# A change to a kernel

A Trainium2 kernel in raw Bass. Each change is traced through the code before it is run; then its result is given, and at the end why.

## The inputs

From the reference program:

~~~python
D_MODEL = 1024
BATCH = 1
SEQ = 512
DEPTH = 1
CTX_LEN = 256
GRID_W = 64
NORM_EPS = 1e-6
RW_HEAD = 64
RW_HEADS = D_MODEL // RW_HEAD
RW_DIM = RW_HEADS * RW_HEAD
RW_DECAY_LORA = 64
RW_AAA_LORA = 64
RW_GATE_LORA = 128
RW_GN_EPS = 64e-5
RW_COLS = 3 * RW_DIM + 2 * RW_DECAY_LORA + 2 * RW_AAA_LORA + RW_GATE_LORA
RW_SPLITS = (RW_DIM, 2 * RW_DIM, 3 * RW_DIM, 3 * RW_DIM + 2 * RW_DECAY_LORA, 3 * RW_DIM + 2 * RW_DECAY_LORA + 2 * RW_AAA_LORA)
SSM_DIM = 2 * D_MODEL
SSM_HEAD = 64
SSM_HEADS = SSM_DIM // SSM_HEAD
SSM_GROUPS = 4
SSM_HPG = SSM_HEADS // SSM_GROUPS
SSM_STATE = 128
SSM_CONV = 5
SSM_CHUNK = 128
SSM_BC = SSM_GROUPS * SSM_STATE
SSM_CONV_DIM = SSM_DIM + 2 * SSM_BC
SSM_COLS = SSM_DIM + SSM_CONV_DIM + 2 * SSM_HEADS
GATE_COLS = 2 * D_MODEL
N_IN = RW_COLS + SSM_COLS + GATE_COLS
IN_SPLITS = (RW_COLS, RW_COLS + SSM_COLS)
N_EXPERTS = 16
EXPERT_FF = 1024
EC_CAPACITY = 2
F32 = jnp.float32
DEPTH_2 = 2
N_MIXERS = 2
N_HGRN_LAYERS = DEPTH_2 // 2
def setup_inputs(seed=0):
    out = dict(first_inputs(seed))
    for name, value in second_inputs(seed + 1).items():
        if name != "x":
            out[name + "_2"] = value
    return out
def setup_inputs(seed=0):
    import zlib
    import numpy as np
    out = dict(_drawn_inputs(seed))
    spreads = {}
    factors = {'norm2_post': 8.0,
     'rw_w2': 3.039,
     'rw_a0': 3.124,
     'rw_ln_w': 6.165,
     'rw_ln_b': 5.531,
     'ssm_conv_b': 2.825,
     'ssm_d': 4.442,
     'ssm_norm': 4.393,
     'ctx_2': 3.279,
     'norm1_g_2': 4.995,
     'norm2_g_2': 2.816,
     'attn_q_gain_2': 8.0,
     'attn_k_gain_2': 8.0,
     'attn_sink_2': 8.0,
     'hgrn_o_gain_2': 8.0,
     'hgrn_lb_logits_2': 6.599,
     'ffn_conv_b_2': 8.0}
    for name, (base, spread) in spreads.items():
        noise = np.random.default_rng([zlib.crc32(name.encode()), seed]).standard_normal(out[name].shape)
        drawn = base * np.exp(spread * noise) if base else spread * noise
        out[name] = jnp.asarray(drawn.astype(out[name].dtype))
    for name, factor in factors.items():
        out[name] = (out[name] * factor).astype(out[name].dtype)
    return out
~~~

## The kernel

This version passes the check below. Parts that the changes do not touch are left out, as marked.

~~~python
from contextlib import ExitStack
import numpy as np
import concourse.bass as bass
from concourse import mybir
F32 = mybir.dt.float32
F32R = mybir.dt.float32r
ALU = mybir.AluOpType
ACT = mybir.ActivationFunctionType
AX = mybir.AxisListType.X
P = 128
BANK = 512
class Stage(ExitStack):
# ... lines 13 to 15 left out
    def sem(self, name):
        self.sems.append(self.nc.alloc_semaphore(name))
        return self.sems[-1]
# ... lines 19 to 27 left out
LAT, CTX = 512, 256
TOK = LAT + CTX
CH = 128
# ... lines 31 to 34 left out
def rwkv(nc, pt, loras, params, edges, consts, ya):
    w2, a2, g2 = loras
    TILES, LEVELS, RAW = KD, 7, TOK + 3
    ORDER = ((4, 5, 0, 1, 2, 3), (5, 4, 3, 2, 1, 0))
    PIECES = ((0, LAT, 0), (LAT, TOK, 1))
    BA, BR, KA, KR = 0, 24, 40, 64
    with Stage(nc) as ctx:
        def sb(n, shape, dt=F32):
            return ctx.enter_context(nc.sbuf_tensor(f"rw_{n}", shape, dt))
        def sem(n):
            return ctx.sem(f"rw_{n}")
        raw = sb("raw", [P, 3, RAW])
        small = sb("small", [P, 3, TOK])
        rk = sb("rk", [P, 2, TOK])
        val = sb("val", [P, 2, TOK])
        par, col, edge = sb("par", [P, 2, 16]), sb("col", [P, 2, 8]), sb("edge", [P, 8])
        edge_col = sb("edge_col", [P, 4])
        lora_w = sb("lora_w", [P, 2, 3, P])
        ident, blockones, centre = sb("ident", [P, CH]), sb("blockones", [P, CH]), sb("centre", [P, CH])
        tiny = sb("tiny", [P, 4])
        mask_g = sb("mask_g", [P, 2, 4, CH])
        mask_x = sb("mask_x", [P, LEVELS, 3, 64], mybir.dt.uint8)
        keep = sb("keep", [P, 6 * (CH + 1)])
        work = sb("work", [P, 4, 2, 6, CH + 1])
        halves = sb("halves", [P, 2, 2, TOK])
        kk, rstd = sb("kk", [P, TOK]), sb("rstd", [P, TOK])
        bonus = sb("bonus", [P, 2, LAT])
        ar = sb("ar", [P, 2, 6, 2, CH])
# ... lines 63 to 66 left out
        mt, g0 = sb("mt", [P, 4, 2, CH]), sb("g0", [P, 4, 2, CH])
        st, sf = sb("st", [P, 5, 2, CH]), sb("sf", [P, 2, CH])
        fac = sb("fac", [P, 2, 6])
        ys, yq, outp = sb("ys", [P, LAT]), sb("yq", [P, LAT]), sb("outp", [P, LAT])
        edge_raw = mg[:].rearrange("p k n -> p (k n)")[:, 0:3 * RAW].rearrange("p (n t) -> p n t", n=3)
        big = ctx.enter_context(nc.psum_tensor("rw_big", [P, 8, BANK], F32))
        flat = big[:].rearrange("p b n -> p (b n)")
        sig, run, up, down = (work[:, n] for n in range(4))
        aa, keff = halves[:, 0], halves[:, 1]
        bm, km = bk[:, 0], bk[:, 1]
# ... lines 77 to 94 left out
        def bank_ap(n, off, dims):
            return bass.AP(big, n * BANK + off, [[8 * BANK, P]] + dims)
        def slot(kind, d, c, h):
            return kind + d * (12 if kind in (BA, KA) else 8) + 2 * c + h
        T_BANK, X_BANK, XT_BANK, HOP, Y = (0, 1), (2, 3), (4, 5), 6, 7
        UNITS = [(lv, u) for lv in range(LEVELS) for u in range(3)]
# ... lines 101 to 114 stand in the diff
        def shifted_part(s, n, a, b):
            return rk[:, n, a:b] if n < 2 else val[:, s, a:b]
        with nc.Block() as block:
            @block.sync
            def _(sp):
# ... lines 120 to 126 left out
                def tile_weights(i):
                    sp.dma_start(par[:, i % 2], params[i]).then_inc(par_in, 16)
                    for n, w in enumerate((w2, a2, g2)):
                        sp.dma_start(lora_w[:, i % 2, n], w[:, i * P:(i + 1) * P]).then_inc(par_in, 16)
# ... lines 131 to 135 left out
                for i in range(TILES):
                    if i:
                        sp.wait_ge(shifted, i)
# ... lines 139 to 143 left out
                    if i >= 2:
                        sp.wait_ge(out_done, i - 1)
# ... lines 146 to 148 left out
                for i in range(TILES - 2, TILES):
                    sp.wait_ge(out_done, i + 1)
                    sp.dma_start(ya[i], outp[:]).then_inc(stored, 16)
                sp.wait_ge(stored, 16 * TILES)
            @block.gpsimd
            def _(pool):
# ... lines 155 to 161 left out
                def weigh_centre(i):
                    s = i % 2
                    mu = par[:, s, 0:6].rearrange("p (n m) -> p n m", m=2)
                    pool.wait_ge(par_in, 64 * i + 64)
# ... lines 166 to 171 left out
                    for n in range(3):
                        for a, b, o in PIECES[:1 + (n > 0)]:
                            last = pool.tensor_scalar(shifted_part(s, n, a, b), raw[:, n, a + 1 + o:b + 1 + o], col[:, s, n:n + 1], None, ALU.mult)
# ... lines 175 to 185 stand in the diff
                    last.then_inc(eye_done, 1)
                    if i + 1 < TILES:
# ... lines 188 to 190 left out
            def _(dve):
# ... lines 192 to 209 left out
                def shift_step(i, k):
# ... lines 211 to 216 left out
                        dve.drain()
                    out = shifted_part(s, n, a, b)
# ... lines 219 to 235 stand in the diff
                        dve.wait_ge(yr_done, i + 1)
                        dve.tensor_tensor(ys[:], bank(HOP), yq[:], ALU.mult).then_inc(cent_used, 1)
                    elif step == 1:
                        dve.drain()
                        dve.tensor_scalar(ys[:], ys[:], par[:, s, 13:14], par[:, s, 14:15], ALU.mult, ALU.add)
# ... lines 241 to 243 left out
                    elif step == 3:
                        dve.drain()
                        dve.tensor_tensor(ys[:], ys[:], yq[:], ALU.add)
                    else:
                        dve.drain()
# ... lines 249 to 293 stand in the diff
                        for h in range(2):
                            bank_j = bank(2 * d + h)
# ... lines 296 to 323 left out
                def post(i, c, d):
                    k = 2 * c + d
                    n = ORDER[d].index(c)
                    b = bank(2 + k % 4)
                    dve.wait_ge(post_ready, 12 * i + k + 1)
                    if 1 <= n < 5:
                        last = dve.tensor_tensor(mt[:, n - 1, d], b[:, 0:CH], blockones[:], ALU.mult)
                    if c < 4:
                        last = dve.tensor_tensor(ar[:, d, c, 1], b[:, CH:2 * CH], ar[:, d, c, 1], ALU.add)
                    if n < 5:
                        out = g0[:, n - 1, d] if n else st[:, 0, d]
                        last = dve.scalar_tensor_tensor(out, b[:, 2 * CH:3 * CH], fac[:, d, c:c + 1], blockones[:], ALU.mult, ALU.mult)
                    last.then_inc(post_done, 1)
                edges_shift()
# ... lines 338 to 348 stand in the diff
                            dve.tensor_tensor(bonus[:, i % 2], keff[:, 0, 0:LAT], keff[:, 1, 0:LAT], ALU.add)
                        elif c == 1:
                            dve.scalar_tensor_tensor(bonus[:, i % 2], rk[:, 0, 0:LAT], par[:, i % 2, 12:13], bonus[:, i % 2], ALU.mult, ALU.mult).then_inc(bonus_done, 1)
                        if i and c:
                            readout(i - 1, c - 1)
                        elif not c:
                            dve.drain()
                    dve.wait_ge(eye_done, i + 1)
                    for n in range(N_UNITS):
# ... lines 358 to 368 stand in the diff
            def _(act):
                act.wait_ge(edge_shifted, 1)
                act.activation(small[:, 0], small[:, 0], ACT.Tanh)
                act.activation(small[:, 2, 0:LAT], small[:, 2, 0:LAT], ACT.Sigmoid).then_inc(edge_done, 1)
                def y_copy(i):
                    act.wait_ge(y_ready, i + 1)
                    act.copy(ys[:], bank(Y)).then_inc(ys_done, 1)
                def y_square(i):
                    act.wait_ge(cent_ready, i + 1)
                    act.activation(yq[:], bank(HOP), ACT.Square).then_inc(yq_done, 1)
                def y_rstd(i):
                    act.wait_ge(var_ready, i + 1)
# ... lines 381 to 414 stand in the diff
                    if k < 2:
                        count = (4, 2)[k]
# ... lines 417 to 425 left out
                def copy_t(i, n):
# ... lines 427 to 430 left out
                        act.wait_ge(xx_ready, 18 * i + n - 4)
                    act.copy(t1_ap(n % 2, 0, [[4 * CH + w, 2], [CH, 4]] + split(lv)),
# ... lines 433 to 467 stand in the diff
                def outputs(i):
                    pe.wait_ge(hop_done, 4 * i + 4)
                    for c in range(4):
                        for d in range(2):
                            n = ORDER[d].index(c)
                            last = pe.matmul(big[:, Y, c * CH:(c + 1) * CH], st[:, n - 1, d], ar[:, d, c, 1], start=False, stop=c == 3 and d == 1)
                    last.then_inc(y_ready, 1)
                def centred(i):
                    pe.wait_ge(ys_done, i + 1)
                    pe.matmul(bank(HOP), centre[:], ys[:], start=True, stop=True).then_inc(cent_ready, 1)
                def variance(i):
                    pe.wait_ge(yq_done, i + 1)
                    pe.matmul(bank(Y), blockones[:], yq[:], start=True, stop=True).then_inc(var_ready, 1)
                def bonus_gate(i):
                    pe.wait_ge(cent_used, i + 1)
# ... lines 483 to 515 stand in the diff
                        d, c = divmod(k - 2, 6)
                        sources = [ar[:, d, c, 0], bm[:, d, c], km[:, d, c]]
                    for n, src in enumerate(sources):
                        last = pe.transpose(b[:, n * CH:(n + 1) * CH], src, ident[:])
                    last.then_inc(tr_ready, 1)
                def products(i, c):
# ... lines 522 to 529 stand in the diff
                                rows = slice(64 * h, 64 * h + 64)
                                moving = ar[rows, d, c].rearrange("p a n -> p (a n)")[:, 0:width]
                                last = pe.matmul(big[:, 2 * d + h, n * width:(n + 1) * width], src[rows, d, c], moving, start=True, stop=True)
# ... lines 533 to 579 left out
                def value_outputs(i):
                    if i:
                        pe.wait_ge(out_done, i)
# ... lines 583 to 587 left out
                def solve(i, c):
                    if c >= 2:
                        pe.wait_ge(wu_copied, 6 * i + c - 1)
# ... lines 591 to 598 left out
                def apply(i, c):
                    pe.wait_ge(wu_copied, 6 * i + c + 1)
                    for d in range(2):
                        k, n = 2 * c + d, ORDER[d].index(c)
                        b = 2 + k % 4
                        if k >= 4:
                            pe.wait_ge(post_done, 12 * i + k - 3)
# ... lines 606 to 619 left out
                            for m in HALF:
                                last = pe.matmul(big[m[0]:m[1], b, 2 * CH:3 * CH], bkt[:, c, d, 0, m[0]:m[1]], u_all, start=False, stop=True)
# ... lines 622 to 638 stand in the diff
                        if i and c == 2:
                            bonus_gate(i - 1)
# ... lines 641 to 651 left out
                        right(i, n)
                    solve(i, 0)
# ... lines 654 to 660 stand in the diff
                    hop(TILES - 1, n)
                outputs(TILES - 1)
                centred(TILES - 1)
                variance(TILES - 1)
                bonus_gate(TILES - 1)
# ... lines 666 to 670 left out
def ssm(nc, pt, dt_bias, a_log, d_skip, params, consts, u_out):
    with Stage(nc) as ctx:
        def sb(n, shape, dt=F32):
            return ctx.enter_context(nc.sbuf_tensor(f"ss_{n}", shape, dt))
        def sem(n):
            return ctx.sem(f"ss_{n}")
        NG = 4
        ident, tri, ones, one = sb("ident", [P, CH]), sb("tri", [P, 2, CH]), sb("ones", [P, CH]), sb("one", [P, 1])
        ident_r, mask_r = sb("ident_r", [P, CH], F32R), sb("mask_r", [P, 2, 4, CH], F32R)
        bias, alog, skip = sb("bias", [64, 1]), sb("alog", [P, 64]), sb("skip", [P, 32])
        par = sb("par", [P, NG * 6, 8])
# ... lines 682 to 693 left out
        big = ctx.enter_context(nc.psum_tensor("ss_big", [P, 8, 512], F32))
        ROWS_B, INTER, STATE, TR = (4, 5), 6, 7, 7
        DT, DTA, CUM, ECUM, ETOT, WJ, NCUM = range(7)
        ORDER = ([4, 5, 0, 1, 2, 3], [5, 4, 3, 2, 1, 0])
# ... lines 698 to 702 left out
        S = {n: sem(n) for n in names}
# ... lines 704 to 720 left out
        with nc.Block() as block:
            @block.sync
            def _(sp):
                def load_group(g):
# ... lines 725 to 727 left out
                    for a, n, first in ((0, 4, g * 4 + XBC_T), (4, 1, g + XBC_T + 16), (5, 1, g + XBC_T + 20)):
                        sp.dma_start(nat[:, a:a + n, :], pt[first:first + n, :, 0:LAT].rearrange("a p t -> p a t")).then_inc(S["group_in"], 16)
                        sp.dma_start(raw[:, a:a + n, LAT + 4:LAT + 4 + CTX], pt[first:first + n, :, LAT:TOK].rearrange("a p t -> p a t")).then_inc(S["group_in"], 16)
# ... lines 731 to 736 left out
                sp.wait_ge(S["pads"], 1)
# ... lines 738 to 740 left out
                for g in range(NG):
                    if g + 2 < NG:
                        load_group(g + 2)
                    sp.wait_ge(S["out_done"], g + 1)
# ... lines 745 to 749 left out
            def _(dve):
# ... lines 751 to 758 left out
                def silu(g, pair):
                    dve.wait_ge(S["sig_done"], 3 * g + pair + 1)
# ... lines 761 to 763 left out
                dve.drain().then_inc(S["pads"], 1)
# ... lines 765 to 781 left out
                flat = lambda k: kinds[:, k].rearrange("p c d h -> p (c d h)")
# ... lines 783 to 796 left out
                for g in range(NG):
                    more = g + 1 < NG
# ... lines 799 to 839 left out
                    last.then_inc(S["out_done"], 1)
            @block.scalar
            def _(act):
# ... lines 843 to 851 left out
                def gate(g, pair):
# ... lines 853 to 855 left out
                    act.activation(ex_tiles(pair), tiles(g, pair), ACT.Sigmoid).then_inc(S["sig_done"], 1)
# ... lines 857 to 867 left out
                def y_copy(g, k):
                    c = (2, 1, 3, 0)[k]
                    act.wait_ge(S["tmp_used"], 8 * g + 4 + k + 1)
                    act.copy(ys[:, c], big[:, c, :]).then_inc(S["ys_copied"], 1)
# ... lines 872 to 894 left out
                for g in range(NG):
                    more = g + 1 < NG
# ... lines 897 to 926 left out
                    act.activation(ez[:], z[:], ACT.Sigmoid).then_inc(S["z_sig"], 1)
# ... lines 928 to 933 left out
            def _(pool):
                pool.wait_ge(S["kinds_done"], 2)
                for g in range(NG):
                    tok = lambda c: heads(xtok[:, g % 2, 512 * c:512 * c + 512])
                    pool.wait_ge(S["tr_copied"], TURNS * g + 6)
                    for s, (n, d) in enumerate(steps):
# ... lines 940 to 945 left out
                        if s < 4:
                            if 4 * g + s >= 2:
                                pool.wait_ge(S["skip_done"], 4 * g + s - 1)
                            pool.tensor_tensor(heads(xs[:, s % 2]), tok(s), skip[:, GH * g:GH * g + GH].unsqueeze(2).to_broadcast([P, GH, 64]), ALU.mult).then_inc(S["xs_done"], 1)
                        if s == 3:
                            pool.wait_ge(S["tr_copied"], TURNS * g + 7)
                        if n >= 2:
# ... lines 953 to 956 left out
                            for half in range(2):
                                b = 2 * m + half
                                pool.wait_ge(S["exp_done"], b + 1)
                                pool.tensor_tensor(seg[:, b % 4], seg[:, b % 4], cbt[:, g % 2, c].unsqueeze(1).to_broadcast([P, 4, CH]), ALU.mult).then_inc(S["g_done"], 1)
            @block.tensor
            def _(pe):
# ... lines 963 to 1009 left out
                for g in range(NG):
                    more = g + 1 < NG
# ... lines 1012 to 1083 left out
def moe(nc, h_in, router, w1, w3, w2, consts, out):
    KH = KD // 2
    PAIRS = N_EXP // 2
    with Stage(nc) as ctx:
        def sb(n, shape, dt=F32):
            return ctx.enter_context(nc.sbuf_tensor(f"ex_{n}", shape, dt))
        def sem(n):
            return ctx.sem(f"ex_{n}")
# ... lines 1092 to 1111 left out
        big = ctx.enter_context(nc.psum_tensor("ex_big", [P, 8, 512], F32))
        S = {n: ctx.sem(f"ro_{n}") for n in (
            "loaded ht_in logits maxed exped aff_done rows_ready slots_done cols_ready hot_done ht_ready ht_copied ht_split xe_ready xe_copied sel_ready sel_done").split()}
# ... lines 1115 to 1124 left out
        with nc.Block() as block:
# ... lines 1126 to 1146 left out
            def _(pe):
# ... lines 1148 to 1190 left out
                for e in range(N_EXP):
                    par, pair = e % 2, e // 2
# ... lines 1193 to 1234 left out
            def _(act):
# ... lines 1236 to 1246 left out
                for e in range(N_EXP):
                    par, pair = e % 2, e // 2
# ... lines 1249 to 1261 left out
            def _(dve):
# ... lines 1263 to 1317 left out
                for e in range(N_EXP):
                    par, pair = e % 2, e // 2
# ... lines 1320 to 1343 left out
def attention(nc, qkv, sinks, gains, consts, o_out):
# ... lines 1345 to 1355 left out
    with Stage(nc) as ctx:
        def sb(n, shape, dt=F32):
            return ctx.enter_context(nc.sbuf_tensor(f"at_{n}", shape, dt))
        ident, blockones, turn = sb("ident", [P, CH]), sb("blockones", [P, CH]), sb("turn", [P, CH])
# ... lines 1360 to 1364 left out
        sq, rstd = sb("sq", [P, 3, TOK]), sb("rstd", [P, 3, TOK])
# ... lines 1366 to 1368 left out
        st = sb("st", [P, 4, 12])
        o = sb("o", [P, 2, 2, TOK])
        big = ctx.enter_context(nc.psum_tensor("at_big", [P, 8, 512], F32))
        flat = big[:].rearrange("p b n -> p (b n)")
        T_BANK, O_BANK = 6, 7
        S = {n: ctx.sem(f"at_{n}") for n in (
            "first_in const_in eps_done head_in0 head_in1 consts_done squares sums_ready rstd_logs rstd_done vt_copied normed turn_ready cos_done roped shared_done scores maxed exped den_done scaled "
            "pt_ready pt_copied pt_copied_act pv_ready o_copied stored0 stored1").split()}
# ... lines 1377 to 1415 left out
        with nc.Block() as block:
# ... lines 1417 to 1502 left out
            def _(act):
# ... lines 1504 to 1535 left out
                def outputs(s):
                    n = index(s)
                    a, b = pair_of(s)
                    g = n // PAIRS
                    act.wait_ge(S["pv_ready"], n + 1)
                    if g >= 2 and n % PAIRS == 0:
                        act.wait_ge(S[f"stored{g % 2}"], 16 * (g // 2))
                    act.copy(o[:, g % 2, a, b * CH:(b + 1) * CH], big[:, O_BANK, 0:CH]).then_inc(S["o_copied"], 1)
# ... lines 1544 to 1701 left out
        self.hi_done, self.ready, self.used = (ctx.sem(f"{name}_{n}") for n in ("w_hi_done", "w_ready", "w_used"))
# ... lines 1703 to 1721 left out
        tiles = w_hi.shape[1]
# ... lines 1723 to 1750 left out
        def sem(n):
            return ctx.sem(f"{name}_{n}")
# ... lines 1753 to 1759 left out
        rstd = sb("rstd", [P, tokens])
        cpar = sb("cpar", [P, FT, 4])
        mod, bias = sb("mod", [P, 2, 48, 2]), sb("bias", [P, 2, 48])
        gains = sb("gains", [P, 2, KD])
        fac = sb("fac", [P, 4, 2, KD])
        eps, ones = sb("eps", [P, 1]), sb("ones", [P, CH])
        acc = [ctx.enter_context(nc.psum_tensor(f"{name}_acc{b}", [P, 2 * BANK], F32)) for b in range(3)]
        sums = ctx.enter_context(nc.psum_tensor(f"{name}_sums", [P, 2 * BANK], F32))
# ... lines 1768 to 1771 left out
        sq_done = [sem("o_sq"), sem("d_sq")]
        sq_added = [sem("o_added"), sem("d_added")]
        sums_done = [sem("o_sums"), sem("d_sums")]
        rstd_done = [sem("o_rstd"), sem("d_rstd")]
        scaled = [sem("h_scaled"), sem("t_scaled")]
        shifted = [sem("h_shifted"), sem("t_shifted")]
        h_ready = [sem("h_ready"), sem("t_ready")]
        pads, gate_ready, value_ready, gate_done, conv_done, sig_done, value_done = (sem(n) for n in (
            "pads", "gate_ready", "value_ready", "gate_done", "conv_done", "sig_done", "value_done"))
# ... lines 1781 to 1945 left out
                    dve.scalar_tensor_tensor(fac[:, 1, s], mod[:, 0, first["scale"]:first["scale"] + KD, s], 1.0, gains[:, 0], ALU.add, ALU.mult)
                    dve.tensor_copy(fac[:, 2, s], mod[:, 0, GATE2:GATE2 + KD, s])
                    if to_tail:
                        dve.scalar_tensor_tensor(fac[:, 3, s], mod[:, 1, second["scale"]:second["scale"] + KD, s], 1.0, gains[:, 1], ALU.add, ALU.mult)
# ... lines 1950 to 2009 left out
    def __init__(self, ctx, name, count, sq, rstd, sums, ones, eps, on_pe=False):
        self.count, self.sq, self.rstd, self.sums, self.ones, self.eps, self.on_pe = count, sq, rstd, sums, ones, eps, on_pe
# ... lines 2012 to 2047 left out
        act.activation(self.rstd, self.rstd, ACT.Exp, scale=-0.5).then_inc(self.rooted, 1)
# ... lines 2049 to 2059 left out
        def sem(n):
            return ctx.sem(f"{name}_{n}")
# ... lines 2062 to 2071 left out
        rstd = sb("rstd", [P, LAT])
        mod, bias = sb("mod", [P, 48, 2]), sb("bias", [P, 48])
        gains, b_gains = sb("gains", [P, 2, KD]), sb("b_gains", [P, KB])
        fac = sb("fac", [P, 2, KD])
        eps, ones = sb("eps", [P, 1]), sb("ones", [P, CH])
        acc = [ctx.enter_context(nc.psum_tensor(f"{name}_acc{b}", [P, BANK], F32)) for b in range(3)]
        sums = [ctx.enter_context(nc.psum_tensor(f"{name}_sums{b}", [P, BANK], F32)) for b in range(3)]
# ... lines 2079 to 2297 left out
def norm_chain(nc, name, tokens, x_in, x_out, mods, kinds, gain, shift, scale, ones_in, tail, post=None, rows=None):
# ... lines 2299 to 2307 left out
        def sem(n):
            return ctx.sem(f"{name}_{n}")
# ... lines 2310 to 2313 left out
        rstd = sb("rstd", [P, tokens])
        stage = sb("stage", [P, 8, tokens])
        mod, bias = sb("mod", [P, 2, 48, 2]), sb("bias", [P, 2, 48])
        gains, fac = sb("gains", [P, 2, KD]), sb("fac", [P, 2, 2, KD])
        eps, ones = sb("eps", [P, 1]), sb("ones", [P, CH])
        acc = [ctx.enter_context(nc.psum_tensor(f"{name}_acc{b}", [P, 2 * BANK], F32)) for b in range(3)]
        sums = ctx.enter_context(nc.psum_tensor(f"{name}_sums", [P, 2 * BANK], F32))
# ... lines 2321 to 2323 left out
        loaded, consts_done, x_done, scaled, shifted, h_ready, out_free = (sem(n) for n in (
            "loaded", "consts_done", "x_done", "scaled", "shifted", "h_ready", "out_free"))
# ... lines 2326 to 2502 left out
HG = 8
F_T, I_T, Q_T, G_T = 0, 16, 24, 32
HALVES = (64, 32, 16, 8, 4, 2, 1)
def hgrn(nc, hp, lb_logits, gain, consts, out):
    LEVELS = 7
    ORDER = ((4, 5, 0, 1, 2, 3), (5, 4, 3, 2, 1, 0))
    with Stage(nc) as ctx:
        def sb(n, shape, dt=F32):
            return ctx.enter_context(nc.sbuf_tensor(f"hg_{n}", shape, dt))
        def sem(n):
            return ctx.sem(f"hg_{n}")
# ... lines 2514 to 2528 left out
        o, rstd, outp = sb("o", [P, LAT]), sb("rstd", [P, LAT]), sb("outp", [P, LAT])
        big = ctx.enter_context(nc.psum_tensor("hg_big", [P, 8, BANK], F32))
        flat = big[:].rearrange("p b n -> p (b n)")
        SUM, Y = 5, 7
        LEV_F = 2 * 2 * LEVELS * 4 * CH
        const_in, pads, lb_ready, lb_done, span_done = (sem(n) for n in ("const_in", "pads", "lb_ready", "lb_done", "span_done"))
        head_in, v_in = ([sem(f"{n}{s}") for s in range(2)] for n in ("head_in", "v_in"))
        sig_done, ln_done, kq_done = sem("sig_done"), sem("ln_done"), sem("kq_done")
# ... lines 2537 to 2539 left out
        o_ready, o_copied, sum_ready, rstd_done, out_done, stored = (sem(n) for n in ("o_ready", "o_copied", "sum_ready", "rstd_done", "out_done", "stored"))
# ... lines 2541 to 2853 left out
                def outputs(i):
                    pe.wait_ge(st_done, 5 * i + 5)
                    pe.wait_ge(sel_done, PAIRS * i + PAIRS)
                    for c in range(4):
                        dst = big[:, Y, c * CH:(c + 1) * CH]
                        for d in range(2):
                            pe.matmul(dst, state[:, d, ORDER[d].index(c)], qd[:, d, c], start=d == 0, stop=False)
                        last = pe.matmul(dst, vt[:, c], a[:, c], start=False, stop=True)
                    last.then_inc(o_ready, 1)
# ... lines 2863 to 2895 left out
        sem = lambda n: ctx.sem(f"{name}_{n}")
# ... lines 2897 to 2899 left out
        sums = [sb(f"sums{s}", [P, BANK]) for s in range(2)]
# ... lines 2901 to 2979 left out
    keep=np.ones((P,6,CH+1),f); keep[:,:,0]=0
# ... lines 2981 to 3013 left out
    row,q=np.arange(P)[:,None],np.arange(64)[None]
    same=[(row//(2<<k)==q//(1<<k)) for k in range(7)]
# ... lines 3016 to 3025 left out
    def tiles(t, tokens, cols=4):
# ... lines 3027 to 3134 left out
~~~

## The check

Each version is built for the chip and then run in the instruction-level simulator with its race detector on. The run must end, and the outputs must be finite and agree with the reference within bounds. A version can fail by a data race, a semaphore race, a deadlock, NaN or inf, wrong values, a read of memory that it has not written, or a refusal by the build. The simulator fills memory that was never written with NaN and refuses most reads of bytes that still belong to an earlier tile.

## Change 1, to the kernel above

~~~diff
--- before.py
+++ after.py
@@ -101,14 +101,15 @@
         N_UNITS = len(UNITS)
         const_in, edge_in, raw_in, par_in = sem("const_in"), sem("edge_in"), sem("raw_in"), sem("par_in")
         cleared, edge_shifted, edge_done, shifted, centre_done, bonus_done = (sem(n) for n in ("cleared", "edge_shifted", "edge_done", "shifted", "centre_done", "bonus_done"))
-        sq_done, lw_ready, sig_done, la_ready, aa_done = (sem(n) for n in ("sq_done", "lw_ready", "sig_done", "la_ready", "aa_done"))
-        norm_ready, rstd_done, run_ready, decays_done, ops_ready = (sem(n) for n in ("norm_ready", "rstd_done", "run_ready", "decays_done", "ops_ready"))
+        sq_done, piece_ready, piece_done = (sem(n) for n in ("sq_done", "piece_ready", "piece_done"))
+        rstd_done, run_ready, decays_done, ops_ready = (sem(n) for n in ("rstd_done", "run_ready", "decays_done", "ops_ready"))
         g_ready, g_masked, tr_ready, tr_copied, eye_done = (sem(n) for n in ("g_ready", "g_masked", "tr_ready", "tr_copied", "eye_done"))
-        keff_done, km_done = sem("keff_done"), sem("km_done")
         t_ready, t_copied, xx_ready, x_updated = (sem(n) for n in ("t_ready", "t_copied", "xx_ready", "x_updated"))
         pv_ready, pv_copied, wu_ready, wu_copied, post_ready, post_done = (sem(n) for n in ("pv_ready", "pv_copied", "wu_ready", "wu_copied", "post_ready", "post_done"))
         hop_ready, hop_done, y_ready, ys_done, cent_ready, yq_done = (sem(n) for n in ("hop_ready", "hop_done", "y_ready", "ys_done", "cent_ready", "yq_done"))
         var_ready, yr_done, cent_used, bg_ready, out_done, stored = (sem(n) for n in ("var_ready", "yr_done", "cent_used", "bg_ready", "out_done", "stored"))
+        N_PIECES = 8
+        LORA_PIECES = (((0, 0, LAT, 0),), ((0, LAT, TOK, 0), (1, LAT, TOK, CTX)), ((1, 0, LAT, 0),))
         chunks = lambda ap: ap.rearrange("p (c n) -> p c n", n=CH)
         def key_decay(d):
             return (down[:, 0, :, 1:], up[:, 1, :, 0:CH])[d]
@@ -175,11 +176,6 @@
                     last.then_inc(centre_done, 1)
                 weigh_centre(0)
                 for i in range(TILES):
-                    pool.wait_ge(keff_done, i + 1)
-                    for d in range(2):
-                        pool.wait_ge(decays_done, 2 * i + d + 1)
-                        pool.tensor_tensor(km[:, d], chunks(keff[:, d]), key_decay(d), ALU.mult).then_inc(km_done, 1)
-                    pool.drain()
                     pool.wait_ge(ops_ready, 2 * i + 2)
                     for n in range(6):
                         last = pool.tensor_copy(work_ap(n * 8 * CH, [[CH, 8], [1, CH]]), ident[:].unsqueeze(1).to_broadcast([P, 8, CH]))
@@ -219,17 +215,18 @@
                     step = dve.scalar_tensor_tensor(out, raw[:, n, a + 2 * m + o:b + 2 * m + o], par[:, s, 2 * n + m:2 * n + m + 1], out, ALU.mult, ALU.add)
                     if k == 9:
                         step.then_inc(shifted, 1)
-                def hops(i):
-                    for n in range(1, 5):
-                        for d in range(2):
-                            f = fac[:, d, ORDER[d][n]:ORDER[d][n] + 1]
-                            dve.scalar_tensor_tensor(sf[:, d], st[:, n - 1, d], f, g0[:, n - 1, d], ALU.mult, ALU.add)
-                        dve.drain()
-                        dve.wait_ge(hop_ready, 4 * i + n)
-                        for d in range(2):
-                            f = fac[:, d, ORDER[d][n]:ORDER[d][n] + 1]
-                            dve.scalar_tensor_tensor(st[:, n, d], big[:, HOP, (n % 2 * 2 + d) * CH:(n % 2 * 2 + d + 1) * CH], f, sf[:, d], ALU.mult, ALU.add)
-                        dve.drain().then_inc(hop_done, 1)
+                def hop(i, n, between=None):
+                    for d in range(2):
+                        f = fac[:, d, ORDER[d][n]:ORDER[d][n] + 1]
+                        dve.scalar_tensor_tensor(sf[:, d], st[:, n - 1, d], f, g0[:, n - 1, d], ALU.mult, ALU.add)
+                    if between is not None:
+                        between()
+                    dve.drain()
+                    dve.wait_ge(hop_ready, 4 * i + n)
+                    for d in range(2):
+                        f = fac[:, d, ORDER[d][n]:ORDER[d][n] + 1]
+                        dve.scalar_tensor_tensor(st[:, n, d], big[:, HOP, (n % 2 * 2 + d) * CH:(n % 2 * 2 + d + 1) * CH], f, sf[:, d], ALU.mult, ALU.add)
+                    dve.drain().then_inc(hop_done, 1)
                 def readout(i, step):
                     s = i % 2
                     if step == 0:
@@ -249,45 +246,70 @@
                         if i:
                             dve.wait_ge(stored, 16 * i)
                         dve.tensor_tensor(outp[:], bank(Y), ys[:], ALU.mult).then_inc(out_done, 1)
-                def prepare(i):
-                    s = i % 2
+                def pads():
                     dve.memset(sig[:, :, :, 0:1], 0.0)
                     dve.drain()
-                    flat_of = lambda t, d: t[:, d].rearrange("p c n -> p (c n)")
+                def running(i, d):
+                    dve.wait_ge(piece_done, N_PIECES * i + 2 + d)
+                    dve.tensor_tensor_scan(run[:, d].rearrange("p c n -> p (c n)"), keep[:], sig[:, d].rearrange("p c n -> p (c n)"), 0.0, ALU.mult, ALU.add)
+                def centred_run(i, d):
+                    dve.drain()
+                    dve.tensor_tensor(sig[:, d], run[:, d], run[:, d, :, 64:65].to_broadcast([P, 6, CH + 1]), ALU.subtract).then_inc(run_ready, 1)
+                def key_rate(i, d):
+                    dve.wait_ge(piece_done, N_PIECES * i + 5 + d)
+                    dve.tensor_scalar(keff[:, d], aa[:, d], par[:, i % 2, 11:12], col[:, i % 2, 7:8], ALU.mult, ALU.add)
+                def key_rated(d):
+                    if d == 0:
+                        dve.drain()
+                    dve.tensor_tensor(keff[:, d], keff[:, d], rk[:, 1], ALU.mult)
+                def early(i, k):
+                    if k == 0:
+                        pads()
+                    elif k in (3, 5):
+                        running(i, k == 5)
+                    elif k in (6, 7):
+                        centred_run(i, k - 6)
+                    elif k in (8, 9):
+                        key_rate(i, k - 8)
+                    elif k in (10, 11):
+                        key_rated(k - 10)
+                def unit_key(i):
+                    dve.wait_ge(rstd_done, i + 1)
+                    dve.scalar_tensor_tensor(kk[:], rk[:, 1], par[:, i % 2, 10:11], rstd[:], ALU.mult, ALU.mult)
+                def removal(d):
+                    dve.scalar_tensor_tensor(bm[:, d], chunks(kk[:]), -1.0, chunks(aa[:, d]), ALU.mult, ALU.mult)
+                def decayed_key(i, d):
+                    dve.wait_ge(decays_done, 2 * i + d + 1)
+                    dve.tensor_tensor(km[:, d], chunks(keff[:, d]), key_decay(d), ALU.mult)
+                def late(i):
+                    if i:
+                        hop(i - 1, 1, lambda: unit_key(i))
+                        hop(i - 1, 2, lambda: removal(0))
+                        hop(i - 1, 3, lambda: removal(1))
+                        hop(i - 1, 4, lambda: decayed_key(i, 0))
+                    else:
+                        unit_key(i)
+                        dve.drain()
+                        removal(0)
+                        removal(1)
+                        dve.drain()
+                        decayed_key(i, 0)
                     for d in range(2):
-                        dve.wait_ge(sig_done, 2 * i + d + 1)
-                        dve.tensor_tensor_scan(flat_of(run, d), keep[:], flat_of(sig, d), 0.0, ALU.mult, ALU.add)
-                    dve.drain()
-                    for d in range(2):
-                        dve.tensor_tensor(sig[:, d], run[:, d], run[:, d, :, 64:65].to_broadcast([P, 6, CH + 1]), ALU.subtract).then_inc(run_ready, 1)
-                    for d in range(2):
-                        dve.wait_ge(aa_done, 2 * i + d + 1)
-                        dve.tensor_scalar(keff[:, d], aa[:, d], par[:, s, 11:12], col[:, s, 7:8], ALU.mult, ALU.add)
-                    dve.drain()
-                    for d in range(2):
-                        last = dve.tensor_tensor(keff[:, d], keff[:, d], rk[:, 1], ALU.mult)
-                    last.then_inc(keff_done, 1)
-                    dve.wait_ge(rstd_done, i + 1)
-                    dve.scalar_tensor_tensor(kk[:], rk[:, 1], par[:, s, 10:11], rstd[:], ALU.mult, ALU.mult)
-                    dve.drain()
-                    for d in range(2):
-                        dve.scalar_tensor_tensor(bm[:, d], chunks(kk[:]), -1.0, chunks(aa[:, d]), ALU.mult, ALU.mult)
-                    dve.drain()
-                    if i:
-                        dve.wait_ge(y_ready, i)
-                    for d in range(2):
-                        dve.wait_ge(decays_done, 2 * i + d + 1)
                         r_e = (up[:, 0, :, 1:], down[:, 1, :, 0:CH])[d]
                         a_e = (up[:, 0, :, 0:CH], down[:, 1, :, 1:])[d]
+                        if d:
+                            decayed_key(i, 1)
+                        dve.tensor_tensor(bm[:, d], bm[:, d], key_decay(d), ALU.mult)
                         dve.tensor_tensor(ar[:, d, :, 0], chunks(kk[:]), a_e, ALU.mult)
-                        dve.tensor_tensor(ar[:, d, 0:4, 1], chunks(rk[:, 0, 0:LAT]), r_e[:, 0:4], ALU.mult)
                         if d == 0:
                             dve.tensor_tensor(fac[:, 0, 0:3], up[:, 0, 0:3, CH], down[:, 0, 1:4, 0], ALU.mult)
                             dve.tensor_tensor(fac[:, 0, 4:5], up[:, 0, 4, CH:], down[:, 0, 5, 0:1], ALU.mult)
                             dve.tensor_tensor(fac[:, 0, 5:6], up[:, 0, 5, CH:], down[:, 0, 0, 0:1], ALU.mult)
+                            if i:
+                                dve.wait_ge(y_ready, i)
                         else:
                             dve.tensor_tensor(fac[:, 1, 1:6], down[:, 1, 1:6, 0], up[:, 1, 0:5, CH], ALU.mult)
-                        dve.tensor_tensor(bm[:, d], bm[:, d], key_decay(d), ALU.mult).then_inc(ops_ready, 1)
+                        dve.tensor_tensor(ar[:, d, 0:4, 1], chunks(rk[:, 0, 0:LAT]), r_e[:, 0:4], ALU.mult).then_inc(ops_ready, 1)
                 def mask_products(i, c):
                     for d in range(2):
                         dve.wait_ge(g_ready, 12 * i + 2 * c + d + 1)
@@ -338,11 +360,12 @@
                 dve.wait_ge(cleared, 2)
                 for k in range(10):
                     shift_step(0, k)
+                dve.drain()
+                for k in range(12):
+                    early(0, k)
                 for i in range(TILES):
-                    if i:
-                        dve.drain()
-                        hops(i - 1)
-                    prepare(i)
+                    dve.drain()
+                    late(i)
                     for c in range(6):
                         mask_products(i, c)
                         if c == 0:
@@ -358,11 +381,13 @@
                         update(i, n)
                         if i + 1 < TILES and 3 <= n < 13:
                             shift_step(i + 1, n - 3)
-                    for c in range(6):
-                        for d in range(2):
-                            post(i, c, d)
+                    for k in range(12):
+                        post(i, k // 2, k % 2)
+                        if i + 1 < TILES:
+                            early(i + 1, k)
                 dve.drain()
-                hops(TILES - 1)
+                for n in range(1, 5):
+                    hop(TILES - 1, n)
                 for step in range(5):
                     readout(TILES - 1, step)
             @block.scalar
@@ -381,34 +406,32 @@
                     act.activation(yq[:], bank(Y), ACT.Ln, scale=1.0 / 64, bias=tiny[:, 1:2])
                     act.drain()
                     act.activation(yq[:], yq[:], ACT.Exp, scale=-0.5).then_inc(yr_done, 1)
-                def prepare(i):
-                    s = i % 2
+                def key_squares(i):
+                    act.wait_ge(par_in, 64 * i + 64)
                     act.wait_ge(shifted, i + 1)
-                    act.activation(rstd[:], rk[:, 1], ACT.Square, scale=par[:, s, 10:11]).then_inc(sq_done, 1)
-                    act.wait_ge(lw_ready, i + 1)
-                    for d in range(2):
-                        act.activation(sig[:, d, :, 1:], flat[:, 1024 * d:1024 * d + TOK].rearrange("p (c n) -> p c n", n=CH), ACT.Sigmoid,
-                                       bias=par[:, s, 6 + d:7 + d]).then_inc(sig_done, 1)
-                    act.wait_ge(la_ready, i + 1)
-                    for d in range(2):
-                        act.activation(aa[:, d], flat[:, 1024 * d:1024 * d + TOK], ACT.Sigmoid, bias=par[:, s, 8 + d:9 + d]).then_inc(aa_done, 1)
+                    act.activation(rstd[:], rk[:, 1], ACT.Square, scale=par[:, i % 2, 10:11]).then_inc(sq_done, 1)
+                def evict_piece(i, k):
+                    act.wait_ge(piece_ready, N_PIECES * i + k + 1)
+                    if k >= 6:
+                        a, b, _ = PIECES[k - 6]
+                        act.activation(rstd[:, a:b], big[:, HOP, 0:b - a], ACT.Relu, bias=tiny[:, 0:1]).then_inc(piece_done, 1)
+                        return
+                    at = (6, 8)[k // 3]
+                    for d, a, b, o in LORA_PIECES[k % 3]:
+                        out = sig[:, d, a // CH:b // CH, 1:] if k < 3 else chunks(aa[:, d, a:b])
+                        last = act.activation(out, chunks(big[:, HOP, o:o + b - a]), ACT.Sigmoid, bias=par[:, i % 2, at + d:at + d + 1])
+                    last.then_inc(piece_done, 1)
+                def key_norms(i):
                     act.preload_act_table_set("natural_log_exp_and_others")
-                    if i:
-                        y_copy(i - 1)
-                    act.wait_ge(norm_ready, i + 1)
-                    act.activation(rstd[:], flat[:, 4 * BANK:4 * BANK + TOK], ACT.Relu, bias=tiny[:, 0:1])
                     act.drain()
                     act.activation(rstd[:], rstd[:], ACT.Ln, bias=tiny[:, 2:3])
                     act.drain()
                     act.activation(rstd[:], rstd[:], ACT.Exp, scale=-0.5).then_inc(rstd_done, 1)
+                def decays(i):
                     for d in range(2):
                         act.wait_ge(run_ready, 2 * i + d + 1)
                         act.activation(up[:, d], sig[:, d], ACT.Exp, scale=-C_DECAY)
                         act.activation(down[:, d], sig[:, d], ACT.Exp, scale=C_DECAY).then_inc(decays_done, 1)
-                        if i and d == 0:
-                            y_square(i - 1)
-                    if i:
-                        y_rstd(i - 1)
                 def evict_transposed(i, k):
                     act.wait_ge(tr_ready, 14 * i + k + 1)
                     b = bank(4 + k % 2)
@@ -433,35 +456,60 @@
                              bank_ap(T_BANK[n % 2], 0, [[256, 2], [64, 4]] + packed(lv))).then_inc(t_copied, 1)
                 act.wait_ge(cleared, 2)
                 act.wait_ge(const_in, 16 * 6)
+                key_squares(0)
+                for k in range(N_PIECES):
+                    evict_piece(0, k)
                 for i in range(TILES):
-                    act.wait_ge(par_in, 64 * i + 64)
-                    prepare(i)
+                    key_norms(i)
+                    decays(i)
                     for k in range(14):
+                        if i and k == 2:
+                            y_copy(i - 1)
+                            y_square(i - 1)
+                            y_rstd(i - 1)
                         evict_transposed(i, k)
                     for u in range(3):
                         copy_values(i, u)
                     for n in range(3, N_UNITS):
                         copy_t(i, n)
-                    act.preload_act_table_set("sigmoid_and_others")
+                    more = i + 1 < TILES
+                    if more:
+                        act.preload_act_table_set("sigmoid_and_others")
+                        key_squares(i + 1)
                     for c in range(6):
                         act.wait_ge(wu_ready, 6 * i + c + 1)
                         act.copy(wu[:, c].rearrange("p d w h k -> p (d w h k)"), bank(c % 2)).then_inc(wu_copied, 1)
-                act.preload_act_table_set("natural_log_exp_and_others")
+                        if more and 1 <= c < 5:
+                            evict_piece(i + 1, 2 * c - 2)
+                            evict_piece(i + 1, 2 * c - 1)
                 y_copy(TILES - 1)
                 y_square(TILES - 1)
                 y_rstd(TILES - 1)
             @block.tensor
             def _(pe):
                 HALF = ((0, 64), (64, 128))
-                def lora(m, i, ready):
-                    for a, b, _ in PIECES:
-                        for d in range(2):
-                            rows = slice(64 * d, 64 * d + 64)
-                            last = pe.matmul(flat[:, 1024 * d + a:1024 * d + b], lora_w[rows, i % 2, m], small[rows, m, a:b], start=True, stop=True)
-                    last.then_inc(ready, 1)
+                def piece(i, k):
+                    if k == 0:
+                        pe.wait_ge(par_in, 64 * i + 64)
+                        if i > 1:
+                            pe.wait_ge(out_done, i - 1)
+                    else:
+                        pe.wait_ge(piece_done, N_PIECES * i + k)
+                    if k >= 6:
+                        a, b, _ = PIECES[k - 6]
+                        if k == 6:
+                            pe.wait_ge(sq_done, i + 1)
+                        pe.matmul(big[:, HOP, 0:b - a], blockones[:], rstd[:, a:b], start=True, stop=True).then_inc(piece_ready, 1)
+                        return
+                    for d, a, b, o in LORA_PIECES[k % 3]:
+                        rows = slice(64 * d, 64 * d + 64)
+                        last = pe.matmul(big[:, HOP, o:o + b - a], lora_w[rows, i % 2, k // 3], small[rows, k // 3, a:b], start=True, stop=True)
+                    last.then_inc(piece_ready, 1)
                 def hop(i, n):
                     if n > 1:
                         pe.wait_ge(hop_done, 4 * i + n - 1)
+                    elif i + 1 < TILES:
+                        pe.wait_ge(piece_done, N_PIECES * (i + 2))
                     for d in range(2):
                         last = pe.matmul(big[:, HOP, (n % 2 * 2 + d) * CH:(n % 2 * 2 + d + 1) * CH], mt[:, n - 1, d], st[:, n - 1, d], start=True, stop=True)
                     last.then_inc(hop_ready, 1)
@@ -483,33 +531,12 @@
                     pe.wait_ge(yr_done, i + 1)
                     pe.matmul(bank(HOP), blockones[:], bonus[:, i % 2], start=True, stop=True)
                     pe.matmul(bank(Y), lora_w[:, i % 2, 2], small[:, 2, 0:LAT], start=True, stop=True).then_inc(bg_ready, 1)
-                def prepare(i):
-                    pe.wait_ge(par_in, 64 * i + 64)
-                    if i:
-                        pe.wait_ge(wu_copied, 6 * i)
-                        pe.wait_ge(post_done, 12 * i)
-                    lora(0, i, lw_ready)
-                    if i:
-                        hop(i - 1, 1)
-                    pe.wait_ge(sq_done, i + 1)
-                    for a, b, _ in PIECES:
-                        last = pe.matmul(flat[:, 4 * BANK + a:4 * BANK + b], blockones[:], rstd[:, a:b], start=True, stop=True)
-                    last.then_inc(norm_ready, 1)
-                    if i:
-                        hop(i - 1, 2)
-                        hop(i - 1, 3)
-                    pe.wait_ge(sig_done, 2 * i + 2)
-                    lora(1, i, la_ready)
-                    if i:
-                        hop(i - 1, 4)
-                        outputs(i - 1)
-                        centred(i - 1)
                 def transposes(i, k):
                     b = bank(4 + k % 2)
                     if k >= 2:
                         pe.wait_ge(tr_copied, 14 * i + k - 1)
-                    else:
-                        pe.wait_ge(rstd_done, i + 1)
+                    elif k == 0 and i == 0:
+                        pe.wait_ge(shifted, 1)
                     if k < 2:
                         sources = [val[:, i % 2, c * CH:(c + 1) * CH] for c in ((0, 1, 2, 3), (4, 5))[k]]
                     else:
@@ -522,8 +549,6 @@
                     for d in range(2):
                         if c:
                             pe.wait_ge(g_masked, 24 * i + 4 * c - 2 + 2 * d)
-                        else:
-                            pe.wait_ge(aa_done, 2 * i + 2)
                         width = 2 * CH if c < 4 else CH
                         for n, src in enumerate((bm, km)):
                             for h in range(2):
@@ -622,17 +647,28 @@
                         last.then_inc(post_ready, 1)
                 pe.wait_ge(const_in, 16 * 6)
                 pe.wait_ge(edge_done, 1)
+                for k in range(N_PIECES):
+                    piece(0, k)
                 for i in range(TILES):
-                    prepare(i)
-                    for k in range(8):
-                        if k == 2:
-                            if i:
-                                variance(i - 1)
-                            pe.wait_ge(ops_ready, 2 * i + 1)
-                            pe.wait_ge(km_done, 2 * i + 1)
+                    if i:
+                        pe.wait_ge(wu_copied, 6 * i)
+                        pe.wait_ge(post_done, 12 * i)
+                        hop(i - 1, 1)
+                        transposes(i, 0)
+                        hop(i - 1, 2)
+                        transposes(i, 1)
+                        hop(i - 1, 3)
+                        hop(i - 1, 4)
+                        outputs(i - 1)
+                        centred(i - 1)
+                        variance(i - 1)
+                    else:
+                        transposes(i, 0)
+                        transposes(i, 1)
+                    pe.wait_ge(ops_ready, 2 * i + 1)
+                    for k in range(2, 8):
                         transposes(i, k)
                     pe.wait_ge(ops_ready, 2 * i + 2)
-                    pe.wait_ge(km_done, 2 * i + 2)
                     for c in range(6):
                         products(i, c)
                         transposes(i, 8 + c)
@@ -654,7 +690,11 @@
                     for c in range(6):
                         if c < 5:
                             solve(i, c + 1)
+                        if i + 1 < TILES and c < 4:
+                            piece(i + 1, 2 * c)
                         apply(i, c)
+                        if i + 1 < TILES and c < 4:
+                            piece(i + 1, 2 * c + 1)
                 pe.wait_ge(wu_copied, 6 * TILES)
                 pe.wait_ge(post_done, 12 * TILES)
                 for n in range(1, 5):
~~~

### Trace

1. The diff, in its order.
   - Semaphores: `lw_ready`, `la_ready`, `sig_done`, `aa_done`, `norm_ready`, `keff_done` and `km_done` go. `piece_ready` and `piece_done` come, with `N_PIECES = 8` and `LORA_PIECES`.
   - Pool loses the `km` products.
   - DVE: `hops` becomes `hop(i, n, between)`; `prepare` splits into `early(i, k)` (run among the posts of tile i-1) and `late(i)`.
   - ACT: `prepare` splits into `key_squares`, `evict_piece`, `key_norms` and `decays`; the readout calls move to `k == 2`.
   - PE: LoRA and norm matmuls become `piece(i, k)` in bank HOP (6), between solves and applies; the tile head is reordered.

2. Piece shapes. Pieces 0 and 3 are d=0 latent, 512 columns. Pieces 1 and 4 hold two 256-column halves at offsets 0 and 256. Pieces 2 and 5 are d=1 latent. Each fits one 2 KiB bank. Eviction writes `sig[:, d, a // CH:b // CH, 1:]`, [P,4,128] or [P,2,128], matching `chunks` of the PSUM slice. Pieces 6 and 7 give 512 and 256 columns of `rstd`. All of `sig`, `aa` and `rstd` is covered.

3. Is HOP overwritten before its eviction? `piece(i,k)` waits `piece_done >= 8i+k`, exactly the evictions of pieces 0..k-1. For k=0, `out_done >= i-1` covers the readout of tile i-2, the last user of HOP before `piece(i,0)`. At i=1 only tile 0's pieces precede, and their evictions are ordered through `rstd_done`, DVE and `ops_ready`. `hop(i-1,1)` waits `piece_done >= 8(i+1)`, so tile i's eight evictions are over. The last tile has no pieces after it, and its `post_done` wait puts PE after the readout in DVE order. Closed.

4. Pieces 1 and 4 issue two matmuls from `rows` 0:64 and 64:128 into the same bank, all four quadrants, with no wait between. Does anything separate them? The Trainium skill's PSUM page says different row tiles may not access one bank at the same time and that software must order them. The removed `lora` put d=0 and d=1 in banks 0-1 and 2-3. The columns are disjoint and each uses `start=True, stop=True`, so no partial sum is lost; the value result is safe. What remains is a possible PE-to-PE bank conflict. The same skill says matmuls start and complete in program order, yet it reports the row-tile collision as measured. Whether the simulator models overlap inside PE is not shown, so this stays open as a risk.

5. `work` is `sig, run, up, down` and also the 6×1024-element identity storage written by Pool. Each plane is 1548 elements. Do the early writes hit inverse blocks still wanted? The body of `solve` is left out. With 1024 elements per chunk, as the Pool loop shapes suggest, `sig` lies in chunks 0-1. ACT's first eviction follows `wu_ready >= 6i+2`, hence solve 1. `pads` follows `post_ready >= 12i+1`, hence apply 0, which PE issues after solve 1. `running` d=0, elements 1548..2321 (chunks 1-2), follows post 3, hence solve 2. d=1, 2322..3095 (to chunk 3), follows post 5, hence solve 3. `decays` writes from 3096 after all six `wu_ready` waits. The staging matches that layout at every step.

6. `running(i,0)` waits `8i+2`: pieces 0 and 1, all of `sig[:,0]`. `running(i,1)` waits `8i+3`, adding piece 2. `pads` drains before them. `centred_run` drains before reading `run`. `key_rate` waits `8i+5` and `8i+6`: pieces 3-4, then 5. `key_rated(0)` drains, covering both `keff` writes before k=10 and k=11. Ordering holds.

7. Deadlock in the tail of tile i? PE: solve0, solve1, piece0, apply0, piece1, solve2, piece2, apply1, and so on. ACT at c=1 waits solve1, copies wu, evicts piece 0, then piece 1. From ACT, apply0 needs only `wu_copied` 1, so PE reaches piece1. solve2 needs `wu_copied` 1. At c=2, solve3 precedes piece4. apply2 needs post 0, which waits on no later piece. DVE at k=5 needs piece 2, issued before apply1. k=8 needs piece 4, issued before apply2. Piece 6 needs `sq_done` from `key_squares(i+1)`, which needs `shifted >= i+2`; that increment comes at update n=12, ahead of ACT's wu waits. No cycle.

8. Tile head. PE: hop1, transposes 0, hop2, transposes 1, hop3, hop4, outputs, centred, variance. ACT finishes `key_norms` and both `decays` first; `run_ready` was posted at k=6,7 of the previous tail. So the `rstd_done` and `decays_done` waits inside `hop` can be met. ACT then takes transposes 0 and 1, then y_copy, square, rstd. DVE's `y_ready >= i` sits after hop4, which `outputs` requires. Variance needs only ACT. Progress holds on all engines.

9. `late` hazards. `unit_key` is drained in hop 1 before `removal`. `bm` is drained in hops 2 and 3 before the decay multiply. `ar[...,1]` is rewritten after `y_ready`, for both d. `km` precedes the final `ops_ready` increment on the same strict-FIFO engine, and PE waits 2i+1 and 2i+2 for it. `fac` is rewritten after the hops that read it. At i=0 explicit drains stand instead.

10. Removed waits. `products(i,0)` dropped `aa_done`, which guarded banks 0-3 against LoRA evictions that are no longer there; `wu_copied 6i` and `post_done 12i` cover other readers. `transposes(i,0)` for i>0 reads `val` after `post_done 12i`, which DVE issues after `shift_step(i,9)`; tile 0 waits `shifted >= 1`. `key_squares(i+1)` overwrites `rstd` after `shifted >= i+2`, later in DVE order than `unit_key(i)`. `aa` is overwritten after solves that depend on `ops_ready`.

11. Tables: the sigmoid set is preloaded before squares and sigmoids when another tile follows. In the last tile the log/exp set stays active, so dropping the final preload changes nothing.

12. Weighing: counts, schedule and lifetimes agree. The riskiest new access by lifetime is the early write into `sig`, closed on the inferred layout by `wu_ready` and `post_ready`. The one unclosed point is the two row tiles sharing HOP in pieces 1 and 4, a possible bank conflict rather than a certain one. The forecast is a pass, with that conflict as the main alternative.

Verdict before the run: it passes the check (chance of passing: 66 in 100).

### Result

The version failed with a data race.

~~~text
PsumBankConflict: PSUM bank conflict (core 0): PE WRITE(rw_big) and the earlier PE WRITE(rw_big) both use PSUM bank 6, partitions 0-31, and nothing orders them: the earlier instruction is PE instruction #3138 and engine PE is only synchronized with PE instructions through #3137. PSUM collision: two Tensor Engine matmuls from different row tiles (stationary operands at SBUF partitions 0 and 64, tiling mode 64x128) write the same PSUM bank quadrant (partitions 0-127 and 0-127) without ordering. The PE array runs different row tiles of one tiling mode concurrently; on trn2 this is NRT error 1004 (PSUM_COLLISION) at 4 or more fp32 columns per matmul and silently wrong sums at 1-2 columns.
Prior Instruction I-8739 :  PE Matmult wait:S[rw_piece_done]>=1 out=[dt.float32@rw_big_set+3072:[[4096, 128], [1, 256]]] in=[dt.float32@rw_small_set+512:[[2304, 64], [1, 256]], dt.float32@rw_lora_w_set:[[768, 64], [1, 128]]] start_tensor_calc=True stop_tensor_calc=True tile_size=(64, 128) tile_position=(0, 0) 
Current Instruction I-8740 :  PE Matmult out=[dt.float32@rw_big_set+3328:[[4096, 128], [1, 256]]] in=[dt.float32@rw_small_set+147968:[[2304, 64], [1, 256]], dt.float32@rw_lora_w_set+49152:[[768, 64], [1, 128]]] start_tensor_calc=True stop_tensor_calc=True tile_size=(64, 128) tile_position=(64, 0)  update:S[rw_piece_ready]++1
~~~

## Trying a fix

Step 4 of the trace found it. The message's `rw_piece_done` >= 1 marks `piece(0, 1)`: I-8739 and I-8740 use row tiles 0 and 64 in bank 6. The second needs a PE wait on the first's completion; piece 4 repeats the slip and is mended by the same lines.

~~~diff
--- before.py
+++ after.py
@@ -102,5 +102,5 @@
         const_in, edge_in, raw_in, par_in = sem("const_in"), sem("edge_in"), sem("raw_in"), sem("par_in")
         cleared, edge_shifted, edge_done, shifted, centre_done, bonus_done = (sem(n) for n in ("cleared", "edge_shifted", "edge_done", "shifted", "centre_done", "bonus_done"))
-        sq_done, piece_ready, piece_done = (sem(n) for n in ("sq_done", "piece_ready", "piece_done"))
+        sq_done, piece_ready, piece_done, row_done = (sem(n) for n in ("sq_done", "piece_ready", "piece_done", "row_done"))
         rstd_done, run_ready, decays_done, ops_ready = (sem(n) for n in ("rstd_done", "run_ready", "decays_done", "ops_ready"))
         g_ready, g_masked, tr_ready, tr_copied, eye_done = (sem(n) for n in ("g_ready", "g_masked", "tr_ready", "tr_copied", "eye_done"))
@@ -504,5 +504,9 @@
                     for d, a, b, o in LORA_PIECES[k % 3]:
                         rows = slice(64 * d, 64 * d + 64)
+                        if o:
+                            pe.wait_ge(row_done, 2 * i + k // 3 + 1)
                         last = pe.matmul(big[:, HOP, o:o + b - a], lora_w[rows, i % 2, k // 3], small[rows, k // 3, a:b], start=True, stop=True)
+                        if a == LAT and o == 0:
+                            last.then_inc(row_done, 1)
                     last.then_inc(piece_ready, 1)
                 def hop(i, n):
~~~

Only pieces 1 and 4 have a second half, so `row_done` rises twice a tile and the waits ask for `2 * i + 1` and `2 * i + 2`. Each increment is issued before its wait, so no cycle arises. Other pieces are parted by `piece_done`. The first run stopped in tile 0, so a later fault in the staged writes to `work`, whose readers are left out, may still show. Chance of passing: 74 in 100.

The patched version passed the check.

The run confirms that ordering the halves of pieces 1 and 4 removes the reported fault; the patched version was not run on a chip. The patch cures it and gives up only the overlap inside these pairs. "Other pieces are parted by `piece_done`" holds for the waits of pieces 1 to 7 but is too short for piece 0, which has no such wait of its own. From tile 2 on, the wait of `hop(i - 2, 1)` for `piece_done` >= `8i` parts it from the pieces before; for tile 1 the order runs through `rstd_done` and `ops_ready`, as step 3 says. The printed lines show no other place to mend.

## Why change 1 failed

The deciding rule is the one step 4 takes from the Trainium skill's PSUM page: row tiles of one tiling mode that share a bank × quadrant need ordering by software, whatever their columns. The old `lora` kept them apart by its address `1024 * d + a`: d=0 wrote banks 0-1, d=1 banks 2-3.

A chip would be harmed: the same page gives error 1004 at four or more fp32 columns, and each half has 256.

The trace in hindsight. Step 4 found the pair and the right rule, then left it: "Whether the simulator models overlap inside PE is not shown, so this stays open as a risk." Step 12 then ranked it "a possible bank conflict rather than a certain one". The printed loop already settled it, against a rule that the step itself cited as measured. Completion of matmuls in program order does not stand against that rule, since the same page asks software to order row tiles.

Step 4's "the value result is safe" was also unsupported. Disjoint columns with `start=True` show only that the accumulation bits do no damage here; they do not show that colliding writes land correctly.

The waits `8i+2` to `8i+6` and `8(i+1)` recompute correctly and stand unchanged in the patched version, which passed. Step 5's reading of `solve` stays an inference.

To carry over. When a change moves matmuls of one tiling mode with stationary operands at different start partitions (here 0 and 64) into one PSUM bank and quadrant, look for a semaphore wait or an explicit drain that orders the second after the first's completion; disjoint columns and PE queue order do not order such row tiles.
